# A change to a kernel

A Trainium2 kernel in raw Bass. Each change is traced through the code before it is run; then its result is given, and at the end why.

## The inputs

From the reference program:

~~~python
D_MODEL = 1024
BATCH = 1
SEQ = 512
DEPTH = 1
CHUNK = 64
EPS = 1e-6
N_BRANCH = 2
CONV_DIM = D_MODEL
CONV_WIDTH = 3
SSM_EXPAND = 2
D_SSM = SSM_EXPAND * D_MODEL
SSM_HEAD_DIM = 64
SSM_HEADS = D_SSM // SSM_HEAD_DIM
SSM_GROUPS = 8
SSM_STATE = 128
SSM_CONV_WIDTH = 4
SSM_CONV_DIM = D_SSM + 2 * SSM_GROUPS * SSM_STATE
DT_MIN = 1e-3
DT_MAX = 1e-1
D_FF = 4 * D_MODEL
N_MOD = 6
N_HEADS_A = 8
HEAD_DIM_A = 64
N_IDX_HEADS = 16
IDX_DIM = 64
TOPK_MAX = 256
N_HEADS_B = 8
QK_NOPE_DIM = 64
QK_ROPE_DIM = 32
V_DIM_B = 64
Q_LORA = 384
KV_LORA = 256
D_MIX = N_HEADS_A * HEAD_DIM_A + N_HEADS_B * V_DIM_B
D_FF_2 = 2816
ROPE_THETA = 10000.0
Q_BLOCK = 128
PROJ_SIZES = (
    N_HEADS_A * HEAD_DIM_A,
    HEAD_DIM_A,
    HEAD_DIM_A,
    N_IDX_HEADS * IDX_DIM,
    IDX_DIM,
    N_IDX_HEADS,
    Q_LORA,
    KV_LORA,
    QK_ROPE_DIM,
)
D_PROJ = sum(PROJ_SIZES)
_drawn_inputs = setup_inputs
def setup_inputs(seed=0):
    out = dict(first_inputs(seed))
    for name, value in second_inputs(seed + 1).items():
        if name != "x":
            out[name + "_2"] = value
    return out
def setup_inputs(seed=0):
    import zlib
    import numpy as np
    out = dict(_drawn_inputs(seed))
    spreads = {}
    factors = {'ssm_conv_b': 8.0,
     'd_skip': 4.972,
     'g_q_lat_2': 5.78,
     'g_kv_lat_2': 3.131,
     'g_ffn2_2': 3.033}
    for name, (base, spread) in spreads.items():
        noise = np.random.default_rng([zlib.crc32(name.encode()), seed]).standard_normal(out[name].shape)
        drawn = base * np.exp(spread * noise) if base else spread * noise
        out[name] = __import__('jax').numpy.asarray(drawn.astype(out[name].dtype))
    for name, factor in factors.items():
        out[name] = (out[name] * factor).astype(out[name].dtype)
    return out
~~~

## The kernel

This version passes the check below. Parts that the changes do not touch are left out, as marked.

~~~python
from contextlib import ExitStack
import numpy as np
import concourse.bass as bass
from concourse import mybir
T = 512
KT = 8
HEADS_A = 8
HEADS_B = 8
IDX_HEADS = 16
TOPK = 128
GROUPS = 8
HID1 = 32
HID2 = 22
PAR = [("b_ada", 48), ("ln1", 8), ("ln2", 8), ("conv_w", 24), ("ssm_w", 128), ("ssm_b", 32),
       ("ssm_norm", 16), ("fnorm", 8), ("gf1", 8), ("gmix", 8), ("gq", 3), ("gkv", 2), ("gf2", 8),
       ("gfin", 8), ("dskip", 16), ("dt_bias", 1), ("a_log", 1)]
PAR_AT = {}
PAR_N = 0
for _name, _n in PAR:
    PAR_AT[_name] = PAR_N
    PAR_N += _n
def cols(start, n=128):
    return list(range(start, start + n))
def units():
    out = []
    def k8(name, cs, k0=0, n=KT):
        out.append([(name, 128 * (k0 + k), cs) for k in range(n)])
    def group(g):
        for i in range(2):
            k8("w_in", cols(7168 + 128 * (2 * g + i)))
        k8("w_in", cols(9216 + 128 * g))
        k8("w_in", cols(10240 + 128 * g))
        for i in range(2):
            k8("w_in", cols(5120 + 128 * (2 * g + i)))
# ... lines 35 to 60 left out
    def ffn(gate, up, down):
        for i in range(HID2):
            k8(gate, cols(128 * i))
            k8(up, cols(128 * i))
        for j in range(8):
            for k0, n in ((0, 8), (8, 8), (16, 6)):
                k8(down, cols(128 * j), k0, n)
# ... lines 68 to 71 left out
    def halves(base, heads, start, dim, step):
        return [sum((cols(base + step * h + start + dim // 2 * n, dim // 2) for h in heads), []) for n in range(2)]
# ... lines 74 to 95 left out
class Lane:
    def __init__(self, sem):
        self.sem, self.n, self.todo = sem, 0, []
    def put(self, what, after=(), mark=True):
        waits = [a for a in after if a is not None]
        if mark:
            self.n += 1
        self.todo.append((what, waits, (self.sem, 1) if mark else None))
        return (self.sem, self.n)
    def dma(self, out, in_, slot, after=()):
        waits = [a for a in after if a is not None]
        slot.n += 16
        self.todo.append((lambda e: e.dma_start(out, in_), waits, (slot.sem, 16)))
        return (slot.sem, slot.n)
    def wait(self, *after):
        self.todo.append((None, [a for a in after if a is not None], None))
    def play(self, eng):
        had = {}
        for what, waits, signal in self.todo:
            for sem, count in waits:
                if had.get(sem, 0) < count:
                    eng.wait_ge(sem, count)
                    had[sem] = count
            if what is not None:
                i = what(eng)
                if signal is not None:
                    i.then_inc(signal[0], signal[1])
class Slot:
    def __init__(self, sem):
        self.sem, self.n = sem, 0
class Split:
    def __init__(self, hi, lo):
        self.hi, self.lo, self.ready = hi, lo, []
def program(nc, d, probe=None, upto=99):
    F, R, I32 = mybir.dt.float32, mybir.dt.float32r, mybir.dt.int32
    ALU, ACT, AX = mybir.AluOpType, mybir.ActivationFunctionType, mybir.AxisListType
    N_UNITS = d["w"].shape[0]
    WIDTH = [len(u[0][2]) for u in units()]
    SIZE = [len(u) * w for u, w in zip(units(), WIDTH)]
    ctx = ExitStack()
    with ctx:
        def sb(name, shape, dt=F):
            return ctx.enter_context(nc.sbuf_tensor(name, shape, dt))
        def sem(name):
            return ctx.enter_context(nc.semaphore(name))
        pe, act, dve, pool, sp = (Lane(sem(n)) for n in ("pe", "act", "dve", "pool", "sp"))
# ... lines 142 to 145 left out
        WORDS = 52304
        RING = 5
        UAT = WORDS - 8192
        RAT = UAT - 2048 * RING
        BASE = nc.sbuf_base
        placed = []
        UAT = WORDS - 8192
        def area(at, n, dt=F):
            assert at + n <= (WORDS if at >= RAT else RAT), (at, n)
            placed.append(nc.alloc_sbuf_tensor_at(f"a{len(placed)}", [128, n], dt, offset=BASE + 4 * at))
            return placed[-1][:, :]
        PS = ctx.enter_context(nc.psum_tensor("PS", [128, 8, 512], F))
        bank = [PS[:, b, :] for b in range(8)]
        def P(name, i, n=1):
            return par[:, PAR_AT[name] + i:PAR_AT[name] + i + n]
        def split_at(at):
            return Split(area(at, 512, R), area(at + 512, 512, R))
        U = [split_at(UAT + 1024 * k) for k in range(KT)]
        def mm(out, lhsT, rhs, start, stop, after=(), mark=False):
            return pe.put(lambda e: e.matmul(out, lhsT, rhs, start=start, stop=stop), after, mark)
        def tr(out, in_, after=(), mark=False, k=128):
            return pe.put(lambda e: e.transpose(out, in_, ident[0:k, 0:k]), after, mark)
        def acti(out, in_, func, after=(), scale=None, bias=None, accum=None):
            kw = {}
            if scale is not None:
                kw["scale"] = scale
            if bias is not None:
                kw["bias"] = bias
            if accum is not None:
                kw["accum_out"] = accum
            return act.put(lambda e: e.activation(out, in_, func, **kw), after)
        def tt(lane, out, a, b, op, after=()):
            return lane.put(lambda e: e.tensor_tensor(out, a, b, op), after)
        def ts(lane, out, a, s1, op0, after=(), s2=None, op1=None):
            if op1 is None:
                return lane.put(lambda e: e.tensor_scalar(out, a, s1, None, op0), after)
            return lane.put(lambda e: e.tensor_scalar(out, a, s1, s2, op0, op1), after)
        def stt(lane, out, a, s, b, op0, op1, after=(), accum=None):
            if accum is None:
                return lane.put(lambda e: e.scalar_tensor_tensor(out, a, s, b, op0, op1), after)
            return lane.put(lambda e: e.scalar_tensor_tensor(out, a, s, b, op0, op1, accum_out=accum),
                            after)
        def memset(lane, out, v, after=()):
            return lane.put(lambda e: e.memset(out, v), after)
        def to_split(s, src, after, free=(), lane=None):
            h = acti(s.hi, src, ACT.Copy, list(after) + list(free))
            lo = tt(lane or dve, s.lo, src, s.hi.bitcast(F), ALU.subtract, [h] + list(after) + list(free))
            s.ready = [h, lo]
            return lo
        W_RAW = [area(RAT + 2048 * i, 1024) for i in range(RING)]
        W_LO = [area(RAT + 2048 * i, 1024, R) for i in range(RING)]
        W_HI = [area(RAT + 2048 * i + 1024, 1024, R) for i in range(RING)]
# ... lines 198 to 201 left out
        def load(u):
            while len(loaded) < min(u + 1, N_UNITS):
                v = len(loaded)
                i, n = v % RING, SIZE[v]
                gone = [used[v - RING]] if v >= RING else []
                loaded.append(sp.dma(W_RAW[i][:, 0:n], d["w"][v, :, 0:n], w_slot[i], gone))
        def need(u):
            while len(split) < min(u + 1, N_UNITS):
                v = len(split)
                i, n = v % RING, SIZE[v]
                h = acti(W_HI[i][:, 0:n], W_RAW[i][:, 0:n], ACT.Copy, [loaded[v]])
                lane = pool if v in to_pool else dve
                lo = tt(lane, W_LO[i][:, 0:n], W_RAW[i][:, 0:n], W_HI[i][:, 0:n].bitcast(F), ALU.subtract, [h])
                split.append([h, lo])
        def ahead():
            u = len(used)
            load(u + RING - 1)
            need({4: 6}.get(u, u + 3))
            return u
# ... lines 221 to 224 left out
        def next_bank():
            b = Gemm.banks[Gemm.turn % len(Gemm.banks)]
            Gemm.turn += 1
            return b
        def cell(u, blk, x, out, first, last, after, mark):
            n = WIDTH[u]
            wh, wl = (w[u % RING][:, n * blk:n * blk + n] for w in (W_HI, W_LO))
            out = out[0:n]
            mm(out, wh, x.hi, first, False, split[u][0:1] + x.ready + list(after))
            mm(out, wh, x.lo, False, False)
            return mm(out, wl, x.hi, False, last, split[u][1:], mark)
        def product(xs, b=None, first=True, last=True):
            u = ahead()
            b = next_bank() if b is None else b
            for k, x in enumerate(xs):
                start, end = first and k == 0, k == len(xs) - 1
                done = cell(u, k, x, bank[b], start, last and end, Gemm.free[b] if start else (), end)
            used.append(done)
            return b, done
        def side(n, xs, bs=None):
            u = ahead() if used else 0
            bs = bs or [next_bank() for _ in range(n)]
            got = [None] * n
            for k, x in enumerate(xs):
                for i in range(n):
                    end = k == KT - 1
                    got[i] = cell(u + i, k, x, bank[bs[i]], k == 0, end,
                                  Gemm.free[bs[i]] if k == 0 else (), end)
            used.extend(got)
            return list(zip(bs, got))
        def rsqrt(x, at, after):
            n = x.shape[-1]
            y, a, b = (small[:, at + i * n:at + (i + 1) * n] for i in range(3))
            t = ts(dve, y.bitcast(I32), x.bitcast(I32), -0.5, ALU.mult, after, 1597463007.0, ALU.add)
            for _ in range(3):
                t = tt(dve, a, y, y, ALU.mult, [t])
                t = stt(dve, b, a, -0.5, x, ALU.mult, ALU.mult, [t])
                t = stt(dve, y, b, 1.5, y, ALU.add, ALU.mult, [t])
            return y, t
        def column_sums(sq, b, after, out, free=()):
            for c in range(4):
                t = tr(bank[b][:, 128 * c:128 * c + 128], sq[:, 128 * c:128 * c + 128],
                       list(after) + list(free), mark=c == 3)
            return dve.put(lambda e: e.tensor_reduce(
                out, bank[b].rearrange("p (a n) -> p a n", a=4), AX.X, ALU.add), [t])
        def broadcast(r, b, after, free=()):
            for c in range(4):
                t = mm(bank[b][:, 128 * c:128 * c + 128], r[:, c:c + 1].broadcast_to([128, 128]), ident[:, :],
                       True, True, list(after) + list(free) + [t_ident], c == 3)
            return t
        one_off = [0]
        def once(lane, out, in_, after=()):
            one_off[0] += 1
            return lane.dma(out, in_, Slot(sem(f"in{one_off[0]}")), after)
        MOD, MODB, G1, G2, DSK, GATE1, TINY, FNG = 0, 48, 96, 104, 112, 128, 136, 200
        X = [area(19456 + 1024 * c, 1024) for c in range(4)]
        TH = [area(24592, 512), area(25104, 512)]
        SILU = area(24592, 1024)
        cB = area(29456, 1024)
        Y2 = [area(30992, 512), area(31504, 512)]
        SQ = [area(32016, 512), area(32528, 512)]
        SQ2 = area(32016, 1024)
        STAGE = [area(1024 * i, 1024) for i in range(16)]
# ... lines 288 to 300 left out
        def mod(m, j, w, t_w, on=None):
            acc = small[:, MOD + 8 * m + j:MOD + 8 * m + j + 1]
            if on is None:
                return stt(dve, w, w, 0.5, cB, ALU.mult, ALU.mult, [t_w, t_c2], accum=acc)
            t = tt(on, w, w, cB, ALU.mult, [t_w, t_c2])
            return acti(w, w, ACT.Copy, [t], scale=0.5, accum=acc)
# ... lines 307 to 309 left out
        t, t1 = None, t_c2
# ... lines 311 to 356 left out
        Y = [split_at(1024 * k) for k in range(KT)]
        PC = [area(8192 + 512 * j, 512) for j in range(8)]
        PSB = [area(12288 + 512 * j, 512) for j in range(8)]
        XS = [[area(16384 + 1024 * i + 512 * n, 512) for n in range(2)] for i in range(2)]
        BT, CT = area(18432, 512), area(18944, 512)
        ABC = [area(19456 + 2048 * i, 2048).rearrange("p (h n) -> p h n", h=4) for i in range(2)]
        XP = [area(23552 + 520 * i, 520) for i in range(2)]
        Z = [area(25616 + 512 * i, 512) for i in range(2)]
        FB = area(26640, 1024).rearrange("p (i n) -> p i n", i=2)
        SO = area(27664, 768)
        XDT = [area(28432 + 512 * i, 512) for i in range(2)]
        XE = [area(29456 + 768 * i, 768) for i in range(2)]
        TMP = area(33040, 384)
        TOK = area(33424, 448).rearrange("p (a h) -> p a h", a=14)
        PAIRS = [(0, 1), (0, 2), (0, 3), (1, 2), (1, 3), (2, 3)]
        t_zero = [memset(pool, XP[i][:, 0:3], 0.0) for i in range(2)]
        t_dsk = ts(dve, small[:, DSK:DSK + 16], P("dskip", 0, 16), 0.5, ALU.mult, [t_par])
        ADA = [area(17408, 1024), area(27664, 1024)]
# ... lines 375 to 377 left out
        def more_ada():
            if len(ada_in) < len(ada_left):
                i = len(ada_in)
                m, j = ada_left[i]
                ada_in.append(sp.dma(ADA[i % 2], d["ada"][8 * m + j], ada_slot[i % 2], ada_sum[i - 2:i - 1] if i > 1 else ()))
                if i == 0:
                    return
            if len(ada_sum) < len(ada_left):
                i = len(ada_sum)
                ada_sum.append(mod(*ada_left[i], ADA[i % 2], ada_in[i], pool if i % 2 and i < 24 else None))
        steps = {}
        def step_sizes(b, t):
            H = 32
            tmp = [area(8192 + 512 * i, 512)[0:H, :] for i in range(16)]
            x, a, u, z, z2, q, p, DT, DA, A, FX = tmp[:11]
            E = area(8192 + 512 * 11, 768)[0:H, :]
# ... lines 394 to 442 left out
            slot = Slot(sem("scr"))
# ... lines 444 to 495 left out
        before = None
# ... lines 497 to 520 left out
        D, O, TT, YD, YO = 3, 4, 5, 6, 7
# ... lines 522 to 531 left out
        def load_abc(g):
            abc_ready[g] = sp.dma(ABC[g % 2].rearrange("p h n -> p (h n)"),
                                  d["scr"][4 * g:4 * g + 4].rearrange("h n -> (h n)").partition_broadcast(128),
                                  abc_slot[g % 2], [steps["scr"]] + free["abc"][g % 2])
        def load_fb(g):
            for r in range(2):
                src = d["scr"][32 + 4 * g + r:32 + 4 * g + 4:2].partition_broadcast(64)
                fb_ready[g] = sp.dma(FB[64 * r:64 * r + 64], src, fb_slot, [steps["scr"]] + free["fb"])
        def decay(g, r):
            e = ABC[g % 2][:, r, :].rearrange("p (a n) -> p a n", a=4)
            neg = TOK[:, 4:8, 4 * g + r].unsqueeze(2).broadcast_to([128, 4, 128])
            t1 = tt(pool, e, e, neg, ALU.subtract, [abc_ready[g], steps["tok"]])
            t2 = pool.put(lambda p: p.affine_select(e, e, [[0, 4], [1, 128]], ALU.is_ge, -1e30, base=0,
                                                    channel_multiplier=-1), [t1])
            yield
            m_ready[g, r] = acti(ABC[g % 2][:, r, :], ABC[g % 2][:, r, :], ACT.Exp, [t2])
        def scan(g):
            B, C, X = BT, CT, XS[g % 2]
# ... lines 550 to 648 left out
            def before():
                next(Late.older, None)
                next(Late.newer, None)
            def after(work=iter(())):
                next(Late.newer, None)
                next(Late.decay, None)
                Late.older, Late.newer = Late.newer, work
# ... lines 656 to 683 left out
        def z_tile(k, i, b, t):
            th = TH[i]
            t1 = acti(th, bank[b], ACT.Tanh, [t] + th_free[i], scale=0.5)
            yield
            z_ready[k] = stt(dve, Z[k], th, 1.0, bank[b], ALU.add, ALU.mult, [t1] + z_free[k])
            Gemm.free[b], th_free[i] = [z_ready[k]], [z_ready[k]]
            yield
# ... lines 691 to 731 left out
        GS = [area(20480 + 512 * j, 512) for j in range(8)]
# ... lines 733 to 738 left out
        for j in range(16):
# ... lines 740 to 757 left out
            if j == 6:
                abc_gone = free["abc"][0] + free["abc"][1]
        u_gone = [t]
        RES = [area(16384 + 512 * j, 512) for j in range(8)]
        gone = xs_free[0] + xs_free[1] + bc_free + abc_gone
        t_r = [once(sp, RES[j], d["x"][j], gone) for j in range(8)]
        MT = [TH[0], TH[1]]
        MX = U
        mt_free = [th_free[0], th_free[1]]
        for j in range(8):
# ... lines 768 to 772 left out
            t3 = tt(dve, m, m, PC[j], ALU.add, [t2, pc_ready[j]])
            mt_free[j % 2] = [to_split(MX[j], m, [t3], u_gone)]
        SQA = [area(26624 + 512 * i, 512) for i in range(2)]
        SQT = [area(27648 + 512 * i, 512) for i in range(2)]
        RB, RB1 = area(28672, 512), area(29184, 512)
        TM = [area(30208 + 512 * i, 512) for i in range(7)]
        HID = [split_at(1024 * i) for i in range(16)] + [split_at(20480 + 1024 * i) for i in range(6)]
# ... lines 780 to 784 left out
        def squares(j, scales):
            out = []
            for n, s in enumerate(scales):
                if j == 0:
                    t = acti(SQA[n], RES[j], ACT.Square, [r_ready[j], t_fng] + sqa_free[n], scale=s)
                else:
                    i = (len(scales) * j + n) % 2
                    t = acti(SQT[i], RES[j], ACT.Square, [r_ready[j], t_fng] + sqt_free[i], scale=s)
                    t = tt(dve, SQA[n], SQA[n], SQT[i], ALU.add, [t, sq_ready[n]])
                    sqt_free[i] = [t]
                out.append(t)
            sq_ready[:] = out
        def feed(j, scale, gone):
            h = acti(U[j].hi, RES[j], ACT.Copy, [r_ready[j], t_fng, t_par] + gone, scale=scale)
            lo = stt(dve, U[j].lo, RES[j], scale, U[j].hi.bitcast(F), ALU.mult, ALU.subtract, [h] + gone)
            U[j].ready = [h, lo]
        sq_ready = [None, None]
        t_fng = tt(dve, small[:, FNG:FNG + 8], P("fnorm", 0, 8), P("gf1", 0, 8), ALU.mult, [t_par])
        def root_mean(out):
            m = small[:, TINY:TINY + 4]
            t = column_sums(SQA[0], 6, [sq_ready[0]], m, Gemm.free[6])
            sqa_free[0] = [t]
            t = ts(dve, m, m, 1 / 1024, ALU.mult, [t], 1e-6, ALU.add)
            r, t = rsqrt(m, TINY + 4, [t])
            yield
            t = broadcast(r, 7, [t], Gemm.free[7])
            t = acti(RB, bank[7], ACT.Copy, [t] + rb_free)
            Gemm.free[6], Gemm.free[7] = [t], [t]
            out.append(t)
# ... lines 814 to 824 left out
        for k in range(KT):
# ... lines 826 to 829 left out
            t4 = ts(dve, un, xn, g, ALU.mult, [t3, t_g2] + tm_free[2 + k % 2], sh, ALU.add)
            tl = tt(pool if k % 2 else dve, U[k].lo, un, U[k].hi.bitcast(F), ALU.subtract, [t4, t_h, t_wo])
            tm_free[k % 2], tm_free[2 + k % 2] = [t_h, t4], [tl]
            U[k].ready = [t_h, tl]
# ... lines 834 to 837 left out
        for half in range(2):
            first = side(2, U) if half == 0 else []
            for i in range(16):
# ... lines 841 to 844 left out
                t2 = tt(dve, TM[k], TM[k], TM[k], ALU.mult, [t1])
                tm_free[k] = [to_split(HID[i], TM[k], [t2], [t_down])]
            t_up = t
            for j in range(8):
# ... lines 849 to 857 left out
        def ffn(chain, got, aside, down_gone, then):
# ... lines 859 to 862 left out
            for i in range(HID2):
# ... lines 864 to 871 left out
                tm_free[th], tm_free[c] = [t4], [t5]
                tm_free[a] = [to_split(HID[i], TM[a], [t5], down_gone)]
                next(aside, None)
            rb_free[:] = [t3]
# ... lines 876 to 903 left out
        def normed_residual():
            for j in range(8):
                r_ready[j] = stt(dve, RES[j], RES[j], P("fnorm", j), RB1, ALU.mult, ALU.mult,
                                 [out1[0], r_ready[j]] + U[j].ready)
                yield
        def then_mix(j, gone):
            feed(j, P("gmix", j), [gone])
            squares(j, [1.0])
        got, out1 = [], []
        t_down = ffn(two_root_means(got), got, normed_residual(), [t_down], then_mix)
        QI = [area(512 * i, 512) for i in range(8)]
        QA = [area(4096 + 512 * i, 512) for i in range(4)]
        KA = [area(6144 + 512 * i, 512) for i in range(2)]
        KI = [area(7168 + 512 * i, 512) for i in range(2)]
        B_AT, B_N = [0, 128, 384, 768], [128, 256, 384, 512]
        ACC = [area(8192 + B_AT[q], B_N[q]) for q in range(4)]
        VA = area(9472, 256).rearrange("p (a n) -> p a n", a=4)
        WI = area(9728, 64).rearrange("p (a n) -> p a n", a=4)
        COS_A, SIN_A, COS_B, SIN_B = (area(9792 + 512 * i, 512) for i in range(4))
        COS_K, SIN_K = area(31232, 512), area(31744, 512)
        CQ = [split_at(11840 + 1024 * i) for i in range(3)]
        KX = [area(14912, 512), area(15424, 512)]
        TRI = area(31744, 512)
        MX8 = area(16064, 24)
        STAT = area(16088, 64)
        CKV = [split_at(20480 + 1024 * i) for i in range(2)]
        V = [area(22528 + 512 * i, 512) for i in range(4)]
        LAT = [area(24576 + 512 * i, 512) for i in range(4)] + [area(32256, 512)]
        PB = [[area(24576 + 1024 * i + 512 * r, 512) for r in range(2)] for i in range(4)]
        TURN = [[area(at + 512 * i, 512) for i in range(4)] for at in (29184, 22528)]
        PT = [[area(29696 + 1024 * i + 512 * r, 512) for r in range(2)] for i in range(2)]
        QH = [area(UAT + 512 * i, 512) for i in range(8)]
        KH = [area(UAT + 4096 + 512 * i, 512) for i in range(8)]
        ATT = [split_at(11840 + 1024 * i) for i in range(4)] + [split_at(1024 * i) for i in range(4)]
        tm_all = sum(tm_free, [])
        hid_gone = [t_down] + tm_all
        t_tab = [once(sp, x, d["tab"][i], hid_gone)
                 for i, x in enumerate((COS_K, SIN_K, COS_A, SIN_A, COS_B, SIN_B))]
        t_pad = [memset(dve, x, 0.0, hid_gone) for x in KA + KI][-1]
        turn_free = [list(tm_all), list(tm_all)]
        turns[0] = 0
        class Rope:
            def __init__(self, cos, sin, ready):
                self.cos, self.sin, self.ready = cos, sin, ready
                self.i = turns[0] % 2
                turns[0] += 1
                self.m = TURN[self.i]
            def x(self, src, after, lane=None):
                f = turn_free[self.i]
                self.a = [tt(lane or dve, self.m[n], src, c, ALU.mult, after + self.ready + f)
                          for n, c in ((0, self.cos), (2, self.sin))]
                return self.a
            def y(self, src, after, lane=None):
                f = turn_free[self.i]
                self.b = [tt(lane or dve, self.m[n], src, c, ALU.mult, after + self.ready + f)
                          for n, c in ((1, self.sin), (3, self.cos))]
                return self.b
            def sums(self, rows, outs, after=(), lane=None):
                m = self.m
                t = [tt(lane or dve, outs[n], m[2 * n][rows], m[2 * n + 1][rows], (ALU.subtract, ALU.add)[n],
                        self.a + self.b + list(after)) for n in range(2)]
                turn_free[self.i] = t
                return t
        got = []
# ... lines 968 to 971 left out
        next(chain, None)
        t_turn = [tt(pool, x, x, RB, ALU.mult, [got[0], t_tab[2 + i]]) for i, x in enumerate((COS_A, SIN_A))]
        t_kx = []
        for i, (b, t) in enumerate(first):
            t_kx.append(tt(dve, KX[i], bank[b], RB, ALU.mult, [t, got[0]] + hid_gone))
            Gemm.free[b] = [t_kx[i]]
        for i in range(2):
            for c in range(4):
                t_m = tr(bank[6 + i][:, 128 * c:128 * c + 128], KX[i][:, 128 * c:128 * c + 128],
                         [t_kx[i]] + Gemm.free[6 + i], c == 3)
            mt = bank[6 + i].rearrange("p (a n) -> p a n", a=4)
            t_va = acti(VA[:, :, 32 * i:32 * i + 32], mt[:, :, 64:96], ACT.Copy, [t_m] + hid_gone)
            if i == 0:
                t_wi = acti(WI, mt[:, :, 112:128], ACT.Copy, [t_m] + hid_gone, scale=2.0 ** -5)
            Gemm.free[6 + i] = [(act.sem, act.n)]
        k_turn = Rope(COS_K, SIN_K, t_tab[0:2])
        k_turn.x(KX[0], [t_kx[0]])
        k_turn.y(KX[1], [t_kx[1]], pool)
        t_kr = k_turn.sums(slice(0, 128), KX, [t_m])
        t_k = []
        for n in range(2):
            for x, at in ((KI, 32), (KA, 0)):
                for r in range(2):
                    t_k.append(acti(x[r][64 * n + 32 * r:64 * n + 32 * r + 32], KX[n][at:at + 32], ACT.Copy,
                                    [t_kr[n], t_pad]))
        def index_scores(i, t_q):
            where = {}
# ... lines 999 to 1007 left out
            for q in (3, 2, 1):
                for r in range(2):
                    w = WI[:, q, 2 * i + r:2 * i + r + 1]
                    if i == 0 and r == 0:
                        t = ts(dve, ACC[q], PSR[q][:, r, :], w, ALU.mult, [where[q], t_wi] + hid_gone)
                    else:
                        t = stt(dve, ACC[q], PSR[q][:, r, :], w, ACC[q], ALU.mult, ALU.add,
                                [where[q], acc_ready[q]])
                    acc_ready[q] = t
                relu_free[q] = [t]
        PSR = {3: area(31232, 1024).rearrange("p (r n) -> p r n", r=2),
               2: area(32256, 768).rearrange("p (r n) -> p r n", r=2),
               1: area(33024, 512).rearrange("p (r n) -> p r n", r=2)}
        relu_free = {q: t_kr for q in (1, 2, 3)}
        idx_free = {3: [], 2: [], 1: []}
        Gemm.banks = [0, 1, 2]
        acc_ready = {}
        waiting = []
        for i in range(8):
            b, t = more.pop(0) if more else product(U)
            if i % 2 == 0:
                turn = Rope(COS_A, SIN_A, t_turn)
                Gemm.free[b] = turn.x(bank[b], [t])
            else:
                Gemm.free[b] = turn.y(bank[b], [t])
                for n in range(2):
                    x = QI[i - 1 + n]
                    waiting.append((i - 1 + n, turn.sums(slice(64 * n, 64 * n + 64), (x[0:64], x[64:128]), hid_gone)))
            if len(waiting) > 2:
                index_scores(*waiting.pop(0))
        def top_keys():
            for q in (1, 2, 3):
                acc_ready[q] = pool.put(lambda e, q=q: e.affine_select(
                    ACC[q], ACC[q], [[-1, B_N[q]]], ALU.is_ge, -1e38, base=128 * q, channel_multiplier=1),
                    [acc_ready[q]])
            t = memset(pool, ACC[0], 0.0, hid_gone)
            acc_ready[0] = pool.put(lambda e: e.affine_select(
                ACC[0], ACC[0], [[-1, 128]], ALU.is_ge, -1e30, base=0, channel_multiplier=1), [t])
            yield
            for n in range(TOPK // 8):
                for q in (1, 2, 3):
                    m = MX8[:, 8 * q - 8:8 * q]
                    t = dve.put(lambda e, m=m, q=q: e.max(m, ACC[q]), [acc_ready[q]])
                    acc_ready[q] = dve.put(lambda e, m=m, q=q: e.match_replace(ACC[q], m, ACC[q], -2e38), [t])
                    yield
            for q in (1, 2, 3):
                acc_ready[q] = ts(dve, ACC[q], ACC[q], -1.5e38, ALU.is_gt, [acc_ready[q]], -1e30, ALU.mult)
            yield
        selecting = top_keys()
        def select(n):
            for _ in range(n):
                next(selecting, None)
        lat_ready = []
        for i in range(5):
            b, t = product(U)
            lat_ready.append(tt(dve, LAT[i], bank[b], RB, ALU.mult, [t] + hid_gone))
            Gemm.free[b] = [lat_ready[i]]
            if waiting:
                index_scores(*waiting.pop(0))
            else:
                select(2)
        def latent_norm(rows, g, n, sq, tiny, b, outs):
            t_s = None
            for x, i in rows:
                dst = SQA[sq] if t_s is None else SQT[sq]
                t = acti(dst, LAT[i], ACT.Square, [lat_ready[i], t_s] + sqa_free[sq] + sqt_free[sq])
                if t_s is not None:
                    t = tt(dve, SQA[sq], SQA[sq], SQT[sq], ALU.add, [t, t_s])
                t_s = t
            m = STAT[:, tiny:tiny + 4]
            yield
            t = column_sums(SQA[sq], b, [t_s], m, Gemm.free[b] + idx_free[2] + idx_free[1])
            sqa_free[sq] = [t]
            t = ts(dve, m, m, 1 / n, ALU.mult, [t], 1e-6, ALU.add)
            r, t = rsqrt(m, TINY + 4 + 16 * sq, [t])
            yield
            t = broadcast(r, b, [t])
            yield
            for x, i in rows:
                t1 = stt(dve, LAT[i], LAT[i], P(g, x), bank[b], ALU.mult, ALU.mult, [t])
                to_split(outs[x], LAT[i], [t1], hid_gone)
            Gemm.free[b] = [t1]
        norms = [latent_norm([(0, 0), (1, 1), (2, 2)], "gq", 384, 0, 0, 6, CQ),
                 latent_norm([(0, 3), (1, 4)], "gkv", 256, 1, 4, 7, CKV)]
        t_qa = []
        for i in range(4):
            b, t = product(U)
            for x in norms:
                next(x, None)
            if i % 2 == 0:
                turn = Rope(COS_A, SIN_A, t_turn)
                Gemm.free[b] = turn.x(bank[b], [t])
            else:
                Gemm.free[b] = turn.y(bank[b], [t])
                for n in range(2):
                    x = QA[i - 1 + n]
                    t_qa.append(turn.sums(slice(64 * n, 64 * n + 64), (x[0:64], x[64:128]), hid_gone))
            select(2)
        u_gone = [(t_in := used[-1])]
        def several(outs):
            u = ahead()
            got = []
            for b, parts in outs:
                for n, (blk, x) in enumerate(parts):
                    t = cell(u, blk, x, bank[b], n == 0, n == len(parts) - 1, Gemm.free[b] if n == 0 else (),
                             n == len(parts) - 1)
                got.append((b, t))
            used.append(t)
            return got
        def half_copy(i, out, src, after):
            if i % 2:
                return dve.put(lambda e: e.tensor_copy(out, src), after)
            return acti(out, src, ACT.Copy, after)
        slot_h = Slot(sem("heads"))
        q_ready, k_ready, v_ready = [[] for _ in range(8)], [[] for _ in range(8)], []
        for h in range(8):
            for n in range(2):
                k_ready[h].append(sp.dma(KH[h][64 + 16 * n:80 + 16 * n], KX[n][96:112], slot_h, t_kr + u_gone))
        for n in range(3):
            outs = [(next_bank(), [(3 * i + k, CQ[k]) for k in range(3)]) for i in range(2)]
            made = several(outs)
            if n == 0:
                turn = Rope(COS_B, SIN_B, t_tab[4:6])
                (b0, t0), (b1, t1) = made
                Gemm.free[b0], Gemm.free[b1] = turn.x(bank[b0], [t0]), turn.y(bank[b1], [t1])
                outs = [turn.m[0], turn.m[2]]
                t = turn.sums(slice(0, 128), outs)
                for h in range(8):
                    for i in range(2):
                        q_ready[h].append(sp.dma(QH[h][64 + 16 * i:80 + 16 * i], outs[i][16 * h:16 * h + 16], slot_h,
                                                 t + u_gone))
            else:
                for i, (b, t) in enumerate(made):
                    for r in range(2):
                        h = 2 * (2 * n - 2 + i) + r
                        t1 = half_copy(i, QH[h][0:64], bank[b][64 * r:64 * r + 64], [t] + u_gone)
                        q_ready[h].append(t1)
                    Gemm.free[b] = [t1]
            select(2)
        outs = [((0, 1, 2, 3)[i], [(2 * i + k, CKV[k]) for k in range(2)]) for i in range(4)]
        Gemm.free[3] = Gemm.free[3] + idx_free[3]
        for i, (b, t) in enumerate(several(outs)):
            for r in range(2):
                t1 = half_copy(i, KH[2 * i + r][0:64], bank[b][64 * r:64 * r + 64], [t] + u_gone)
                k_ready[2 * i + r].append(t1)
            Gemm.free[b] = [t1]
        select(2)
        u = ahead()
        for c in range(4):
            b = 4 + c
            cs = slice(128 * c, 128 * c + 128)
            n = 0
            for k in range(2):
                ws = [w[u % RING][:, 512 * k:512 * k + 512] for w in (W_HI, W_LO)]
                for x, w in ((CKV[k].hi, ws[0]), (CKV[k].lo, ws[0]), (CKV[k].hi, ws[1])):
                    t = mm(bank[b], x[:, cs], w, n == 0, n == 5,
                           split[u] + CKV[k].ready + Gemm.free[b] + idx_free[3] + idx_free[2] + idx_free[1], n == 5)
                    n += 1
            v_ready.append(half_copy(c, V[c], bank[b], [t] + turn_free[0] + turn_free[1]))
            Gemm.free[b] = [v_ready[c]]
        used.append(t)
        select(2)
        heads_in = [(slot_h.sem, slot_h.n)]
        t_tri = memset(pool, TRI, 0.0, relu_free[1] + relu_free[2] + relu_free[3] + heads_in)
        t_tri = pool.put(lambda e: e.affine_select(TRI[:, 384:512], TRI[:, 384:512], [[-1, 128]], ALU.is_ge, -1e30,
                                                   base=0, channel_multiplier=1), [t_tri])
        steps_of = [(t, qs) for t in range(8) for qs in ((3,), (2,), (1, 0))]
        s_free = [list(Gemm.free[b]) for b in range(4)]
        t_free = [list(Gemm.free[b]) for b in (4, 5)]
        out_free = [list(Gemm.free[b]) for b in (6, 7)]
        p_free = [list(heads_in) for _ in range(4)]
        pt_free = [heads_in + relu_free[1] + relu_free[2] + relu_free[3] for _ in range(2)]
        FIG = [[STAT[:, 8 + 12 * i + 4 * n:12 + 12 * i + 4 * n] for n in range(3)] for i in range(4)]
        att_gone = [t_in] + heads_in
        state = {}
        def spans(qs):
            at, out = 0, []
            for q in qs:
                out.append((q, at, at + B_N[q]))
                at += B_N[q]
            return out
        def scores(i):
            t, qs = steps_of[i]
            for r in range(2):
                h, b = (2 * t + r) % 8, 2 * (i % 2) + r
                for q, a, z in spans(qs):
                    rows = slice(128 * q, 128 * q + 128)
                    if t < 4:
                        done = mm(bank[b][:, a:z], QH[h][0:96, rows], KH[h][0:96, 0:B_N[q]], True, True,
                                  heads_in + q_ready[h] + k_ready[h] + s_free[b], q == qs[-1])
                    else:
                        done = mm(bank[b][:, a:z], QA[h // 2][:, rows], KA[r][:, 0:B_N[q]], True, True,
                                  t_qa[h // 2] + t_k + s_free[b], q == qs[-1])
                state["s", i, r] = done
        def masked(i):
# ... lines 1203 to 1205 left out
            for r in range(2):
                b = 2 * (i % 2) + r
                for n, (q, a, z) in enumerate(spans(qs)):
                    m = top[:, 2 * r + n:2 * r + n + 1]
                    mask = TRI[:, 384 - 128 * q:512] if t < 4 else ACC[q]
                    tm = dve.put(lambda e, a=a, z=z, b=b, r=r, m=m, mask=mask: e.tensor_tensor_reduce(
                        PB[i % 4][r][:, a:z], bank[b][:, a:z], mask, 1.0, -3e38, ALU.add, ALU.max, m),
                        [state["s", i, r], t_tri if t < 4 else acc_ready[q]] + p_free[i % 4])
                s_free[b] = [tm]
            n = len(qs)
# ... lines 1216 to 1223 left out
        def normed(i):
# ... lines 1225 to 1227 left out
            x = total[:, 0:4].rearrange("p (r n) -> p r n", r=2)[:, :, 0:n]
            tr_ = dve.put(lambda e: e.reciprocal(x, x), [state["e", i]])
            out = []
            for r in range(2):
                for n, (q, a, z) in enumerate(spans(qs)):
                    p = PB[i % 4][r][:, a:z]
                    w = total[:, 2 * r + n:2 * r + n + 1]
                    if r == 0:
                        out.append(ts(pool, p, p, w, ALU.mult, [tr_]))
                    elif i < 12:
                        out.append(acti(p, p, ACT.Copy, [tr_], scale=w))
                    else:
                        out.append(ts(dve, p, p, w, ALU.mult, [tr_]))
            state["p", i] = out
        def turned(i):
            t, qs = steps_of[i]
            for r in range(2):
                for q, a, z in spans(qs):
                    for c in range(a, z, 128):
                        last = q == qs[-1] and c + 128 == z
                        done = tr(bank[4 + r][:, c:c + 128], PB[i % 4][r][:, c:c + 128],
                                  state["p", i] + t_free[r], last)
                n = z
                if r == 0:
                    te = acti(PT[i % 2][r][:, 0:n], bank[4 + r][:, 0:n], ACT.Copy, [done] + pt_free[i % 2])
                else:
                    te = dve.put(lambda e: e.tensor_copy(PT[i % 2][1][:, 0:n], bank[5][:, 0:n]),
                                 [done] + pt_free[i % 2])
                t_free[r] = [te]
                state["t", i, r] = te
            p_free[i % 4] = [done]
        def values(i):
            t, qs = steps_of[i]
            b = 6 + t % 2
            for q, a, z in spans(qs):
                for s in range(q + 1):
                    for r in range(2):
                        h = 2 * t + r
                        v = V[s][:, 64 * h:64 * h + 64] if t < 4 else VA[:, s, :]
                        done = mm(bank[b][64 * r:64 * r + 64, 128 * q:128 * q + 128], v,
                                  PT[i % 2][r][:, a + 128 * s:a + 128 * s + 128], s == 0, s == q,
                                  [state["t", i, r], t_va] + v_ready + out_free[t % 2],
                                  s == q and r == 1 and q == qs[-1])
            pt_free[i % 2] = [done]
            if qs[-1] == 0:
                out_free[t % 2] = [to_split(ATT[(t + 4) % 8], bank[b], [done], att_gone)]
        N_STEPS = len(steps_of)
        for i in range(-2, N_STEPS + 1):
# ... lines 1276 to 1282 left out
            if 0 <= i < N_STEPS:
                turned(i)
            if 0 <= i - 1:
                values(i - 1)
# ... lines 1287 to 1304 left out
        def then_end(j, gone):
            squares(j, [1.0])
# ... lines 1307 to 1311 left out
        for _ in root_mean(got):
            pass
        out_slot = Slot(sem("out"))
        for j in range(8):
            o = (TM + [RB1])[j]
            t = stt(dve, o, RES[j], P("gfin", j), RB, ALU.mult, ALU.mult, [got[0], r_ready[j]] + sum(tm_free, []))
            t_out = (sp, act)[j % 2].dma(d["out"][j], o, out_slot, [t])
        sp.wait(t_out)
        assert len(used) == N_UNITS
        block = ctx.enter_context(nc.Block())
        @block.tensor
        def _(e):
            pe.play(e)
        @block.scalar
        def _(e):
            act.play(e)
        @block.vector
        def _(e):
            dve.play(e)
        @block.gpsimd
        def _(e):
            pool.play(e)
        @block.sync
        def _(e):
            sp.play(e)
def rope_tables():
    pos = np.arange(T, dtype=np.float32)
    out = []
    freq = [np.float32(10000.0) ** (-np.arange(0, dim, 2, dtype=np.float32) / np.float32(dim)) for dim in (64, 32)]
    for rows in ([freq[0]] * 3 + [freq[1]] * 2, [freq[0]] * 4, [freq[1]] * 8):
        ang = (np.concatenate(rows)[:, None] * pos[None, :]).astype(np.float32)
        out += [np.cos(ang).astype(np.float32), np.sin(ang).astype(np.float32)]
    return np.stack(out)
def layout(inputs):
# ... lines 1346 to 1348 left out
    for u, blocks in enumerate(plan):
        for i, (name, row, cs) in enumerate(blocks):
            m = a[name][0]
            n, full = len([c for c in cs if c >= 0]), len(cs)
            w[u, :, full * i:full * i + n] = m[row:row + 128, cs[:n]]
    def by_tile(v):
        return v.reshape(-1, 128).T
    par = {
# ... lines 1357 to 1363 left out
        "dt_bias": np.tile(a["dt_bias"][0], 4)[:, None], "a_log": np.tile(a["a_log"][0], 4)[:, None],
# ... lines 1365 to 1370 left out
        "ada": a["w_ada"][0].T.reshape(48, 128, 1024),
        "par": np.concatenate([par[name] for name, _ in PAR], axis=1),
        "ident": np.eye(128, dtype=np.float32),
        "tab": rope_tables(),
    }
def kernel(**inputs):
    import concourse.bacc as bacc
    from concourse.bass_utils import run_bass_kernel_spmd
    arrays = {k: np.ascontiguousarray(v) for k, v in layout(inputs).items()}
    nc = bacc.Bacc("TRN2", target_bir_lowering=False, num_devices=1)
    f32 = mybir.dt.float32
    d = {k: nc.dram_tensor("in_" + k, v.shape, f32, kind="ExternalInput").ap() for k, v in arrays.items()}
    d["scr"] = nc.dram_tensor("scr", (64, T), f32, kind="Internal").ap()
    d["out"] = nc.dram_tensor("out", (KT, 128, T), f32, kind="ExternalOutput").ap()
    program(nc, d)
    r = run_bass_kernel_spmd(nc, [{"in_" + k: v for k, v in arrays.items()}], core_ids=[0])
    y = np.asarray(r.results[0]["out"])
    return np.ascontiguousarray(y.reshape(1024, T).T)[None]
~~~

## The check

Each version is built for the chip and then run in the instruction-level simulator with its race detector on. The run must end, and the outputs must be finite and agree with the reference within bounds. A version can fail by a data race, a semaphore race, a deadlock, NaN or inf, wrong values, a read of memory that it has not written, or a refusal by the build. The simulator fills memory that was never written with NaN and refuses most reads of bytes that still belong to an earlier tile.

## Change 1, to the kernel above

~~~diff
--- before.py
+++ after.py
@@ -934,6 +934,7 @@
         PT = [[area(29696 + 1024 * i + 512 * r, 512) for r in range(2)] for i in range(2)]
         QH = [area(UAT + 512 * i, 512) for i in range(8)]
         KH = [area(UAT + 4096 + 512 * i, 512) for i in range(8)]
+        QH_ALL, KH_ALL = (area(UAT + 4096 * i, 4096).rearrange("p (h n) -> p h n", h=8) for i in range(2))
         ATT = [split_at(11840 + 1024 * i) for i in range(4)] + [split_at(1024 * i) for i in range(4)]
         tm_all = sum(tm_free, [])
         hid_gone = [t_down] + tm_all
@@ -1044,12 +1045,16 @@
             acc_ready[0] = pool.put(lambda e: e.affine_select(
                 ACC[0], ACC[0], [[-1, 128]], ALU.is_ge, -1e30, base=0, channel_multiplier=1), [t])
             yield
-            for n in range(TOPK // 8):
-                for q in (1, 2, 3):
+            found = []
+            for n in range(TOPK // 8 * 3 + 1):
+                if n < TOPK // 8 * 3:
+                    q = 1 + n % 3
                     m = MX8[:, 8 * q - 8:8 * q]
-                    t = dve.put(lambda e, m=m, q=q: e.max(m, ACC[q]), [acc_ready[q]])
+                    found.append((q, m, dve.put(lambda e, m=m, q=q: e.max(m, ACC[q]), [acc_ready[q]])))
+                if n > 0:
+                    q, m, t = found.pop(0)
                     acc_ready[q] = dve.put(lambda e, m=m, q=q: e.match_replace(ACC[q], m, ACC[q], -2e38), [t])
-                    yield
+                yield
             for q in (1, 2, 3):
                 acc_ready[q] = ts(dve, ACC[q], ACC[q], -1.5e38, ALU.is_gt, [acc_ready[q]], -1e30, ALU.mult)
             yield
@@ -1085,7 +1090,7 @@
             yield
             for x, i in rows:
                 t1 = stt(dve, LAT[i], LAT[i], P(g, x), bank[b], ALU.mult, ALU.mult, [t])
-                to_split(outs[x], LAT[i], [t1], hid_gone)
+                to_split(outs[x], LAT[i], [t1], hid_gone, pool)
             Gemm.free[b] = [t1]
         norms = [latent_norm([(0, 0), (1, 1), (2, 2)], "gq", 384, 0, 0, 6, CQ),
                  latent_norm([(0, 3), (1, 4)], "gkv", 256, 1, 4, 7, CKV)]
@@ -1120,9 +1125,9 @@
             return acti(out, src, ACT.Copy, after)
         slot_h = Slot(sem("heads"))
         q_ready, k_ready, v_ready = [[] for _ in range(8)], [[] for _ in range(8)], []
-        for h in range(8):
-            for n in range(2):
-                k_ready[h].append(sp.dma(KH[h][64 + 16 * n:80 + 16 * n], KX[n][96:112], slot_h, t_kr + u_gone))
+        for n in range(2):
+            sp.dma(KH_ALL[64 + 16 * n:80 + 16 * n], KX[n][96:112].unsqueeze(1).broadcast_to([16, 8, 512]), slot_h,
+                   t_kr + u_gone)
         for n in range(3):
             outs = [(next_bank(), [(3 * i + k, CQ[k]) for k in range(3)]) for i in range(2)]
             made = several(outs)
@@ -1132,15 +1137,19 @@
                 Gemm.free[b0], Gemm.free[b1] = turn.x(bank[b0], [t0]), turn.y(bank[b1], [t1])
                 outs = [turn.m[0], turn.m[2]]
                 t = turn.sums(slice(0, 128), outs)
-                for h in range(8):
-                    for i in range(2):
-                        q_ready[h].append(sp.dma(QH[h][64 + 16 * i:80 + 16 * i], outs[i][16 * h:16 * h + 16], slot_h,
-                                                 t + u_gone))
+                slot_t, t_out = Slot(sem("turned")), []
+                for i in range(2):
+                    row = 64 + 128 * i
+                    t_out.append(sp.dma(d["scr"][row:row + 128], outs[i], slot_t, t))
+                for i in range(2):
+                    row = 64 + 128 * i
+                    sp.dma(QH_ALL[64 + 16 * i:80 + 16 * i], d["scr"][row:row + 128].rearrange("(h f) n -> f h n", h=8),
+                           slot_h, t_out[-1:] + u_gone)
             else:
                 for i, (b, t) in enumerate(made):
                     for r in range(2):
                         h = 2 * (2 * n - 2 + i) + r
-                        t1 = half_copy(i, QH[h][0:64], bank[b][64 * r:64 * r + 64], [t] + u_gone)
+                        t1 = half_copy(0, QH[h][0:64], bank[b][64 * r:64 * r + 64], [t] + u_gone)
                         q_ready[h].append(t1)
                     Gemm.free[b] = [t1]
             select(2)
@@ -1148,7 +1157,7 @@
         Gemm.free[3] = Gemm.free[3] + idx_free[3]
         for i, (b, t) in enumerate(several(outs)):
             for r in range(2):
-                t1 = half_copy(i, KH[2 * i + r][0:64], bank[b][64 * r:64 * r + 64], [t] + u_gone)
+                t1 = half_copy(0, KH[2 * i + r][0:64], bank[b][64 * r:64 * r + 64], [t] + u_gone)
                 k_ready[2 * i + r].append(t1)
             Gemm.free[b] = [t1]
         select(2)
@@ -1163,7 +1172,7 @@
                     t = mm(bank[b], x[:, cs], w, n == 0, n == 5,
                            split[u] + CKV[k].ready + Gemm.free[b] + idx_free[3] + idx_free[2] + idx_free[1], n == 5)
                     n += 1
-            v_ready.append(half_copy(c, V[c], bank[b], [t] + turn_free[0] + turn_free[1]))
+            v_ready.append(half_copy(0, V[c], bank[b], [t] + turn_free[0] + turn_free[1]))
             Gemm.free[b] = [v_ready[c]]
         used.append(t)
         select(2)
@@ -1248,7 +1257,7 @@
                         done = tr(bank[4 + r][:, c:c + 128], PB[i % 4][r][:, c:c + 128],
                                   state["p", i] + t_free[r], last)
                 n = z
-                if r == 0:
+                if r == 0 or i < 12:
                     te = acti(PT[i % 2][r][:, 0:n], bank[4 + r][:, 0:n], ACT.Copy, [done] + pt_free[i % 2])
                 else:
                     te = dve.put(lambda e: e.tensor_copy(PT[i % 2][1][:, 0:n], bank[5][:, 0:n]),
@@ -1380,7 +1389,7 @@
     nc = bacc.Bacc("TRN2", target_bir_lowering=False, num_devices=1)
     f32 = mybir.dt.float32
     d = {k: nc.dram_tensor("in_" + k, v.shape, f32, kind="ExternalInput").ap() for k, v in arrays.items()}
-    d["scr"] = nc.dram_tensor("scr", (64, T), f32, kind="Internal").ap()
+    d["scr"] = nc.dram_tensor("scr", (320, T), f32, kind="Internal").ap()
     d["out"] = nc.dram_tensor("out", (KT, 128, T), f32, kind="ExternalOutput").ap()
     program(nc, d)
     r = run_bass_kernel_spmd(nc, [{"in_" + k: v for k, v in arrays.items()}], core_ids=[0])
~~~

### Trace

1. The hunks in diff order:
 - QH_ALL and KH_ALL: new views of words UAT to UAT+8192, shape [128, 8, 512], over QH and KH.
 - `top_keys`: the max and match_replace of q = 1, 2, 3 are interleaved one step apart. Touches ACC[1..3], MX8 and the number of yields.
 - `latent_norm`: the low half of CQ and CKV moves to the Pool lane.
 - K rope rows: sixteen DMAs become two, with a broadcast source.
 - Q rope rows: sixteen DMAs become two stores to `scr` rows 64 to 319 and two loads back, with a new semaphore "turned".
 - `half_copy(0, ...)` for QH, KH and V: all on ScalarE.
 - `turned`: for i < 12 both PT copies are on ScalarE.
 - `scr` grows from 64 to 320 rows.

2. The views. KH_ALL ends at UAT + 8192 = WORDS, so the assert in `area` holds with equality. Index h of the view starts at word 512h, the address of QH[h] and KH[h]. Both are fp32 and the partitions are unchanged.

3. `top_keys` by hand.
 - n=0: max q=1 only. n=1: max q=2, then replace q=1. n=2: max q=3, replace q=2.
 - n=3: max q=1 waits `acc_ready[1]`, set by the replace at n=1, then replace q=3. So MX8[0:8] is overwritten only after its reader has finished.
 - n=24: max q=1, replace q=3, the same shape.
 - n=47: max q=3, replace q=2. n=48: no max, replace q=3.
 Each q gets 16 rounds, 128 keys. The lambdas bind m and q as defaults. The three MX8 slices are disjoint, and every same-engine dependency has a semaphore wait.

4. Does the extra yield leave the threshold instruction unissued? There are 49 loop yields against 48, so the threshold is emitted at call 51 instead of 50. The visible calls: three entries of `waiting` remain at the LAT loop, so its trips 3 and 4 give 4 calls; QA gives 8, the Q products 6, K 2, V 2, in all 22. So 29 calls are needed later instead of 28, before masked(12). The calls in the attention loop are among the lines left out, so this margin cannot be confirmed. It stays as a residual risk.

5. The Pool low half. `to_split(outs[x], LAT[i], [t1], hid_gone, pool)` makes a tensor_tensor with SBUF inputs LAT and hi and SBUF output lo; the bank is read only by the DVE stt. GpSimd's lack of PSUM access is therefore not met. The wait list holds h and t1.
 Who reuses LAT? PB lies at 24576 onward, over LAT[0..3], and is written by the DVE, no longer the same engine as the reader. The chain is: `s.ready = [h, lo]` enters every `cell`, so PE waits for the Pool token before the CQ and CKV products; `masked` waits for `state["s", i, r]`, a later PE matmul. Matmuls complete in order. That closes LAT against PB, and PE's wait also covers the read of lo itself.
 ATT over CQ is written after `done`, again a later PE token.

6. The K DMA. The source KX[n][96:112] is [16, 512], made [16, 8, 512] with a zero step in the middle; the destination KH_ALL[64+16n : 80+16n] is [16, 8, 512]. A repeated source is legal by the DMA rules in the Trainium skill (a source may repeat, a destination may not). Dim 0 carries the partitions on both sides. Rows 64 to 95 are filled for all eight heads, as before. Waits: `t_kr + u_gone`, unchanged. KX is later covered by ATT[3] (14912), whose `att_gone` contains heads_in.

7. The Q round trip. i=0 stores rows 64:192 and i=1 rows 192:320, 128 rows each, ending at 320, the new size. The earlier scan rows are 0 to 63, so there is no overlap. The reload views a block as "(h f) n -> f h n" with h=8, f=16: element (f, h) is row 16h+f, the old `outs[i][16 * h:16 * h + 16]`. The target is partition 64+16i+f, head h, correct.
 Is the DRAM write complete before the read? `t_out[-1:]` is ("turned", 32), the sum of both stores. The skill's rule about DMAs sharing a semaphore makes a partial count unsafe, but 32 is the full total, so both have landed. The second load needs no new wait on the same lane.

8. Does anything overwrite `outs` while the stores read it? Turn parity from zero: k_turn 0, QI 1,0,1,0, QA 1,0, the B turn 1. So m[0] is at 22528 and m[2] at 23552, exactly V[0] and V[2]. The V copies wait only for the product and `turn_free`, the sums, not for a DMA by name.
 Following another path: SP waits "turned" >= 32 before issuing the reload. Call the first Q unit a. Load a+5 is issued on SP after that wait. At V, unit a+4, `need(u + 3)` puts splits up to a+7 on ScalarE, each waiting `loaded[v]`, before the V copies on the same lane. A completed load a+5 or later implies that SP had passed the wait, hence that the stores were finished. All V copies are now on ScalarE behind those waits. The order holds by completion, not merely by queue position.

9. The dropped tokens in `q_ready` and `k_ready`. `scores` lists `heads_in + q_ready[h] + k_ready[h]`; heads_in is slot_h at 4 × 16 = 64, every DMA into QH and KH rows 64 to 95. Nothing waits on an intermediate count of that semaphore.

10. `half_copy(0, ...)`. ScalarE reads PSUM and writes SBUF fp32, legal. For each bank the r=1 copy is last on ScalarE, and its token in Gemm.free covers r=0. QH[0:64] and the DMA rows 64:96 are disjoint. V waits as before.

11. `turned`. For i < 12, r=1 uses `PT[i % 2][r]` and bank[5] with `done` and pt_free. `t_free[1] = [te]` orders the next transpose into bank 5 whichever engine copied. At i=12 the DVE writes PT[0][1] after `pt_free[0]`, the PE token of values(10), which itself waited on the ScalarE copy. Banks 4 and 5 differ, so no cross-engine collision appears.

12. Deadlock? Every new wait names a token already emitted, including the SP wait on "turned", fed by stores emitted before it and by DVE sums emitted earlier still. Lanes play in emission order, so no cycle can form.

13. Weighing: no certain fault is found. The riskiest new access is the store from `outs`, closed by SP's wait on `t_out[-1:]` together with the later `loaded[v]` waits on ScalarE. The open point is the one extra `select` call against unprinted lines; if it were short, masks would be raw scores and values wrong. The forecast is a pass.

Verdict before the run: it passes the check (chance of passing: 85 in 100).

### Result

The version read memory that it had not written, or went out of bounds.

~~~text
RuntimeError: Attempt to read data for sbuf tensor a276_325 (id: 286) accessed memory that's potentially conflicting with
  - a292_341 (line 155, 
~~~

## Trying a fix

The message refuses a read through tensor a276 whose bytes conflict with a292; line 155 belongs to a292 and is likely the allocation in `area`. The message is cut after that. Counting the printed `area` calls from a0 puts 276 before `QH`, so a276 is `QH[0]`; eight `QH` and eight `KH` tensors make a292 `QH_ALL`. The change allocated it as a new tensor. The reload writes rows 64 to 95 through `QH_ALL`, then `scores` reads `QH[h][0:96, rows]` through another tensor. Equal addresses and completed waits do not make it the same tensor. `KH_ALL` and `KH[h]` repeat the slip. Each region needs one tensor for all writers and readers. Slicing at the allocation mends every use and keeps the joined DMAs.

~~~diff
--- before.py
+++ after.py
@@ -933,7 +933,6 @@
         TURN = [[area(at + 512 * i, 512) for i in range(4)] for at in (29184, 22528)]
         PT = [[area(29696 + 1024 * i + 512 * r, 512) for r in range(2)] for i in range(2)]
-        QH = [area(UAT + 512 * i, 512) for i in range(8)]
-        KH = [area(UAT + 4096 + 512 * i, 512) for i in range(8)]
         QH_ALL, KH_ALL = (area(UAT + 4096 * i, 4096).rearrange("p (h n) -> p h n", h=8) for i in range(2))
+        QH, KH = ([x[:, h, :] for h in range(8)] for x in (QH_ALL, KH_ALL))
         ATT = [split_at(11840 + 1024 * i) for i in range(4)] + [split_at(1024 * i) for i in range(4)]
         tm_all = sum(tm_free, [])
~~~

Copies, DMAs and matmuls now share one tensor per region, so the named conflict disappears for both `QH` and `KH`. Slices keep the old addresses and shape [128, 512]; no space or wait changes. `u_gone` still protects all earlier `U` readers. The remaining risks are faults hidden by the early stop: the stores from `turn.m` before `V`, and the extra yield of `top_keys` against left-out calls. The first appears ordered, so a pass is more likely. Chance of passing: 84 in 100.

The patched version passed the check.

The run confirms that sharing each tensor clears the refusal and shows no second fault; the patched version was not run on a chip. It quiets the check while the program does the same at the same addresses, with the same waits, and gives up nothing. "Each region needs one tensor for all writers and readers" is too broad: `U` lies there too, and `W_RAW` and `W_LO` share bytes.

## Why change 1 failed

The deciding rule comes from the check's text: bytes last written under one tensor are refused to most reads under another tensor placed over them. Before the change the DMAs wrote `QH[h]` and `KH[h]` themselves, under the names later read. Only the checker objects: the bytes coincide, and `heads_in` waits for the full DMA count of 64 before the matmul.

The trace in hindsight. Step 2 stopped too early: "Index h of the view starts at word 512h, the address of QH[h] and KH[h]." It proved equal addresses and closed there, leaving open under which tensor a write through `QH_ALL` counts. Each `area` call executes `placed.append(nc.alloc_sbuf_tensor_at(...))` and makes a new tensor, and the check states that it refuses most reads of bytes that still belong to an earlier tile. The printed lines were enough before the run.

Steps 6, 7 and 9 left the same gap: they verified row indices and the semaphore total, not the name under which rows 64 to 95 were written and read. Step 13 therefore ranked the store from `outs` as the riskiest access.

The open point of step 4, the extra `select` call, was no fault in the simulator: the patched version keeps that code and passes. Recounted, its 22 visible calls and the threshold at call 51 hold.

To carry over. When a change adds a second `alloc_sbuf_tensor_at` over live bytes so that one DMA can fill many tensors, check that each later read goes through the same tensor object as the write; equal addresses and a correct semaphore wait do not satisfy this checker.
